# A change to a kernel

A Trainium2 kernel in Tile. Each change is traced through the code before it is run; then its result is given, and at the end why.

## The inputs

From the reference program:

~~~python
D_MODEL = 1024
BATCH = 1
SEQ = 1024
DEPTH = 1
ATT_HEADS = 8
ATT_KV_HEADS = 2
ATT_HEAD_DIM = 64
ATT_GROUP = ATT_HEADS // ATT_KV_HEADS
WINDOW = 128
ATT_BLOCK = 128
RET_HEADS = 4
RET_KEY_DIM = 128
RET_VAL_DIM = 256
RET_CHUNK = 128
D_FF = -(-8 * D_MODEL // (3 * 256)) * 256
EPS = 1e-6
ATT_Q_W = ATT_HEADS * ATT_HEAD_DIM
ATT_KV_W = ATT_KV_HEADS * ATT_HEAD_DIM
RET_QK_W = RET_HEADS * RET_KEY_DIM
RET_V_W = RET_HEADS * RET_VAL_DIM
IN_WIDTHS = (ATT_Q_W, ATT_KV_W, ATT_KV_W, RET_QK_W, RET_QK_W, RET_V_W, RET_V_W, D_MODEL, D_MODEL)
D_IN = sum(IN_WIDTHS)
HEAD_DIM = 64
D_MIX = D_MODEL
D_ATTN = D_MIX // 2
D_SGU = D_MIX - D_ATTN
N_ATTN_HEADS = D_ATTN // HEAD_DIM
N_SGU_GROUPS = D_SGU // HEAD_DIM
SGU_GROUP_DIM = D_SGU // N_SGU_GROUPS
D_IN_PROJ = 3 * D_ATTN + 2 * D_SGU
DILATED_BRANCHES = ((128, 1), (512, 4), (2048, 16))
SGU_CHUNK = 128
D_FF_2 = 4 * D_MODEL
N_REL_BUCKETS = 32
REL_MAX_DISTANCE = 1024
RMS_EPS = 1e-6
LN_EPS = 1e-5
NEG_INF = -1e30
def setup_inputs(seed=0):
    out = dict(first_inputs(seed))
    for name, value in second_inputs(seed + 1).items():
        if name != "x":
            out[name + "_2"] = value
    return out
def setup_inputs(seed=0):
    import zlib
    import numpy as np
    out = dict(_drawn_inputs(seed))
    spreads = {}
    factors = {'norm_mix': 2.763,
     'att_sinks': 28.688,
     'ret_gn_gain': 6.773,
     'norm_ffn': 3.451,
     'sgu_ln_b_2': 5.431}
    for name, (base, spread) in spreads.items():
        noise = np.random.default_rng([zlib.crc32(name.encode()), seed]).standard_normal(out[name].shape)
        drawn = base * np.exp(spread * noise) if base else spread * noise
        out[name] = __import__('jax').numpy.asarray(drawn.astype(out[name].dtype))
    for name, factor in factors.items():
        out[name] = (out[name] * factor).astype(out[name].dtype)
    return out
~~~

## The kernel

This version passes the check below. Parts that the changes do not touch are left out, as marked.

~~~python
from collections import deque
from contextlib import ExitStack
import numpy as np
import concourse.bass as bass
import concourse.tile as tile
from concourse import mybir
from concourse._compat import with_exitstack
F32 = mybir.dt.float32
F32R = mybir.dt.float32r
AF = mybir.ActivationFunctionType
ALU = mybir.AluOpType
PSUM = bass.MemoryType.PSUM
DRAM = bass.MemoryType.DRAM
P = 128
D = 1024
SEQ = 1024
NT = SEQ // P
DFF = 2816
DFF2 = 4096
EPS = 1e-6
LN_EPS = 1e-5
BIG = 3.0e38
# ... lines 23 to 30 stand in the diff
L_BIAS = L_CLS + L_BAND
def _constants():
    c = {}
    ident = np.eye(P, dtype=np.float32)
    j = np.arange(P)[:, None].astype(np.float64)
    i = np.arange(P)[None, :].astype(np.float64)
    dect, dq = [], []
    for h in range(4):
        lg = RET_LOG_G[h]
        dect.append(np.where(i >= j, np.exp(-lg * (j + 1.0)), 0.0) * 128.0 ** -0.5)
# ... lines 41 to 48 left out
    c["c_alibi"] = np.concatenate(
        [np.where(ok, -8.0 * slopes[h] * dist, -8.0e30) for h in range(8)], axis=1
    ).astype(np.float32)
    def bucket(rel):
# ... lines 53 to 56 left out
        return np.where(rel > 0, 16, 0) + np.where(n < 8, n, large)
# ... lines 58 to 73 left out
class Act:
    def __init__(self, k, name, nkt):
        self.k, self.name, self.nkt = k, name, nkt
        self.t = {}
        self.missing = set()
    def expect(self, tiles):
        self.missing |= set(tiles)
    def ensure(self, tiles):
        while self.missing & set(tiles):
            self.k.pump()
    def pair(self, kp, half):
        if (kp, half) not in self.t:
            self.t[(kp, half)] = (
                self.k.S(f"{self.name}h{kp}_{half}", [P, 2, 512], F32R),
                self.k.S(f"{self.name}l{kp}_{half}", [P, 2, 512], F32R),
            )
        return self.t[(kp, half)]
    def half(self, kt, half):
        self.ensure(range(4 * half, 4 * half + 4))
        h, l = self.t[(kt // 2, half)]
        return h[:, kt % 2, :], l[:, kt % 2, :]
    def tok(self, kt, t):
        self.ensure([t])
# ... lines 97 to 105 stand in the diff
        self.tc, self.nc, self.a = tc, tc.nc, a
        self.cp = ctx.enter_context(tc.tile_pool(name="cp", bufs=1))
        self.sp = ctx.enter_context(tc.tile_pool(name="sp", bufs=self.NS))
        self.rp = ctx.enter_context(tc.tile_pool(name="rp", bufs=2))
        self.hp = ctx.enter_context(tc.tile_pool(name="hp", bufs=6))
        self.mp = ctx.enter_context(tc.tile_pool(name="mp", bufs=24))
        self.pm = ctx.enter_context(tc.tile_pool(name="pm", bufs=4, space=PSUM))
        self.pt = ctx.enter_context(tc.tile_pool(name="pt", bufs=3, space=PSUM))
        self.pv = ctx.enter_context(tc.tile_pool(name="pv", bufs=1, space=PSUM))
        self.dp = ctx.enter_context(tc.tile_pool(name="dp", bufs=1, space=DRAM))
        self.n = 0
        self.pend, self.act = deque(), []
        self.chunks, self.pieces = [], []
# ... lines 119 to 121 left out
        self.ahead = 1
        self.mid_pump = True
        self.oldest, self.most = False, 99
        self.late, self.open = [], set()
        self.new = 1
        self.low = self.nc.vector
    def nm(self, s):
        self.n += 1
        return f"{s}_{self.n}"
    def S(self, name, shape=(P, 1024), dt=F32):
        return self.sp.tile(list(shape), dt, tag="s", name=self.nm(name))
    def H(self, name, shape=(P, 512), dt=F32):
        return self.hp.tile(list(shape), dt, tag="h", name=self.nm(name))
    def M(self, name, n):
        return self.mp.tile([P, 8], F32, tag="m", name=self.nm(name))[:, :n]
    def PM(self, name):
        return self.pm.tile([P, 512], F32, tag="mm", name=self.nm(name))
    def PS(self, name):
        return self.PM(name)
    def PT(self, name):
        return self.pt.tile([P, 4, P], F32, tag="tp", name=self.nm(name))
    def PV(self, name):
        return self.pv.tile([P, 512], F32, tag="pv", name=self.nm(name))
    def pump(self, new=None):
        old = list(self.act)
        if self.oldest:
            for g in old:
                self._step(g)
            old = []
        for _ in range(self.new if new is None else new):
            if not self.pend or len(self.act) >= self.most:
                break
            g = self.pend.popleft()
            self.act.append(g)
            self._step(g)
        for g in reversed(old):
            self._step(g)
# ... lines 159 to 169 left out
    def add_piece(self, key, ck, shape, src):
        def emit(r):
            hi = self.S("wh", shape, F32R)
            lo = self.S("wl", shape, F32R)
# ... lines 174 to 180 left out
    def split(self, hi, lo, s, late=False):
        self.nc.scalar.copy(hi, s)
        def rest():
            e.tensor_tensor(lo, s, hi.bitcast(F32), ALU.subtract)
        e = self.low
        if late:
            self.late.append(rest)
        else:
            rest()
    def flush(self, n=None):
        n = len(self.late) if n is None else n
        ops, self.late = self.late[:n], self.late[n:]
        for op in ops:
            op()
# ... lines 195 to 203 left out
    def split_next(self):
        key, ck, emit = self.pieces[self.n_split]
# ... lines 206 to 219 left out
    def tick(self):
        n = len(self.late)
        for _ in range(2):
            if self.n_split < len(self.pieces) and self.n_split - self.n_used < self.ahead:
                self.split_next()
        self.flush(n)
    def get(self, key):
        while key not in self.ready:
            self.flush()
            self.split_next()
        if key in self.open:
            self.flush()
        self.n_used += 1
        return self.ready.pop(key)
# ... lines 234 to 239 left out
        for u, key in enumerate(keys):
# ... lines 241 to 243 left out
    def t2_chunk(self, wa, ca, wb, cb, keys):
        def load(s):
            return lambda r: r.rearrange("p (k s c) -> p k s c", k=8, s=2)[:, :, s, :]
        va = wa[:, ca : ca + P].rearrange("(k p) c -> p k c", p=P)
        vb = wb[:, cb : cb + P].rearrange("(k p) c -> p k c", p=P)
        ck = self.add_chunk([(load(0), va), (load(1), vb)])
        for u, key in enumerate(keys):
# ... lines 251 to 256 left out
        for u, key in enumerate(keys):
# ... lines 258 to 260 left out
    def s_chunks(self, specs):
# ... lines 262 to 280 left out
        for i in range(len(specs)):
            for n in ((2, 5, 1, 3, 6) if i == 0 else (1, 3, 6)):
                put(i, n)
            nxt = i + 1 < len(specs)
# ... lines 285 to 293 left out
    def s_emits(self, view, form):
# ... lines 295 to 298 left out
        def fin(src):
            t = self.S("ws", [P, 2, 4, P], F32R)
            self.split(form(t[:, 0]), form(t[:, 1]), src, late=True)
            return t[:, 0], t[:, 1]
        def comb(key, f):
            def e(r):
                tmp[key] = t = form(self.H("tc", [P, 4, P]))
# ... lines 306 to 308 left out
        sub = lambda o, x, y: nc.vector.tensor_tensor(o, x, y, ALU.subtract)
# ... lines 310 to 316 left out
            4: comb("t4", lambda r, t: sub(t, blk(r, 1, 0), tmp["t2"])),
        }
    def d_chunks(self, w, k0, m, key, order):
        nc = self.nc
        view = lambda r: r[:, : 512 * m].rearrange("p (k c) -> p k c", k=m)
        apart = order.index(2) < order.index(6)
        ck = {(kh, ch): self.add_chunk([self.w_cols(w, k0 + m * kh, m, 512 * ch, 512)])
              for kh, ch in ((0, 0), (0, 1), (1, 1), (1, 0))[: 3 if apart else 4]}
        at = {1: (0, 0), 3: (1, 1), 7: (0, 1), 2: (0, 0) if apart else (1, 0)}
        tmp, own = {}, {}
        sub = lambda o, x, y: nc.gpsimd.tensor_tensor(o, x, y, ALU.subtract)
        nj = (m + 1) // 2
        def piece(p, j):
            ks = slice(2 * j, min(2 * j + 2, m))
            n = ks.stop - ks.start
            def blk(kh, ch):
                if ck[kh, ch] not in self.raw:
                    self.flush()
                    self.load_raw(ck[kh, ch])
                return view(self.raw[ck[kh, ch]])[:, ks, :]
            def t1():
                tmp[j] = self.S("wt", [P, n, 512])
                sub(tmp[j], blk(0, 1), blk(0, 0))
            def emit(r):
                if apart and p == order[0] and j == 0:
                    for i in range(nj):
                        r0, k = (k0 + m + 2 * i) * P, min(2, m - 2 * i)
                        own[i] = self.S("wr", [P, k, 512])
                        nc.sync.dma_start(own[i], w[r0 : r0 + k * P, 0:512].rearrange("(k p) c -> p k c", p=P))
                if p == 2 and apart:
                    t1()
                elif p == 6:
                    sub(tmp[j], blk(1, 1), tmp[j])
                elif p == 3:
                    sub(blk(0, 1), blk(1, 1), blk(0, 1))
                src = (tmp[j] if p in (5, 6) or p == 4 and not apart else own[j] if p == 4 or p == 2 and apart
                       else view(r)[:, ks, :])
                hi = self.S("wh", [P, n, 512], F32R)
                lo = self.S("wl", [P, n, 512], F32R)
                self.split(hi, lo, src, late=True)
                if apart and p == 6:
                    def t4(t=tmp.pop(j)):
                        sub(own[j], own[j], t)
                    self.late.append(t4)
                elif not apart and p == 1:
                    t1()
                elif not apart and p == 2:
                    sub(tmp[j], src, tmp[j])
                if p == 4:
                    (own if apart else tmp).pop(j)
                return hi, lo
            self.add_emit(f"{key}:{p}_{j}", ck[at[p]] if p in at else None, emit)
        for p in order:
            for j in range(nj):
                piece(p, j)
    def upgrade(self, X, S):
        nc = self.nc
        add = lambda o, x, y: nc.vector.tensor_tensor(o, x, y, ALU.add)
        sub = lambda o, x, y: nc.vector.tensor_tensor(o, x, y, ALU.subtract)
        while X.missing:
            yield
        late = []
        def put(i, kp, t):
            hi, lo = self.S(f"S{i}h", [P, 2, 512], F32R), self.S(f"S{i}l", [P, 2, 512], F32R)
            nc.scalar.copy(hi, t)
            S.t[(i, kp)] = (hi, lo)
            late.append((lo, t, hi.bitcast(F32)))
# ... lines 384 to 416 left out
        S.ready = True
    def s_group(self, ps, w, ops, first):
        nc = self.nc
        hi, lo = w
        for i, (xh, xl) in enumerate(ops):
# ... lines 422 to 424 left out
    def s_run(self, X, S, pairs, at={}):
# ... lines 426 to 428 left out
        A = lambda kh, th: [X.half(4 * kh + i, th) for i in range(4)]
# ... lines 430 to 494 left out
    def t_group(self, ps, w, X, half, kts, cs=0):
        nc = self.nc
        hi, lo = w
        n = len(kts)
        for i, kt in enumerate(kts):
            xh, xl = X.half(kt, half)
            wh, wl = hi[:, kt, cs : cs + P], lo[:, kt, cs : cs + P]
# ... lines 502 to 506 left out
    def t_unit(self, w, X, evac, kts=range(8)):
        for half in range(2):
# ... lines 509 to 513 left out
    def m_group(self, ps, X, t, ws, mid=None):
        nc = self.nc
        n = len(ws)
        for i, (kt, wh, wl) in enumerate(ws):
            xh, xl = X.tok(kt, t)
            nc.tensor.matmul(ps, xh, wh, start=(i == 0), stop=False)
            nc.tensor.matmul(ps, xh, wl, start=False, stop=False)
            nc.tensor.matmul(ps, xl, wh, start=False, stop=(i == n - 1))
            if n == 8 and i == 3 and self.mid_pump:
                self.pump()
                if mid is not None:
                    mid()
# ... lines 526 to 539 left out
    def to_feat(self, xn, X, t):
        X.missing.discard(t)
        self._to_feat(xn, X, t)
    def _to_feat(self, xn, X, t):
        nc = self.nc
        for q in range(2):
            tp = self.PT("tp")
            for s in range(4):
                kt = 4 * q + s
# ... lines 549 to 558 left out
    def norm_chain(self, xt, t, g_bc, X):
        nc = self.nc
        xn = self.S("xn")
        ssq = self.M("ssq", 1)
        nc.scalar.activation(xn, xt, AF.Square, accum_out=ssq)
        r = yield from self.rstd(ssq, 1, 1.0 / D, EPS)
        nc.vector.scalar_tensor_tensor(xn, xt, r, g_bc, op0=ALU.mult, op1=ALU.mult)
# ... lines 566 to 571 left out
    def plan(self):
        a = self.a
        w_in = a["w_in"][0]
        def m_full(w, c0, key):
            for c in range(2):
                self.m_chunk(w, 4 * c, 4, c0, 512, [f"{key}_{2 * c}", f"{key}_{2 * c + 1}"])
        for c in range(2):
            m_full(w_in, O_RV + 512 * c, f"rv{c}")
# ... lines 580 to 586 left out
        for c in range(2):
# ... lines 588 to 592 left out
            for u in range(2):
                def src(hi, lo, r, u=u):
                    return hi, lo, r.rearrange("p (k c) -> p k c", k=4)[:, :, u * 256 : u * 256 + 256]
                self.add_piece(f"ao{2 * c + u}", ck, [P, 4, 256], src)
        self.d_chunks(a["w_ret_o"][0], 0, 4, "ro", ORD_R)
        self.d_chunks(a["w_out"][0], 0, 4, "wo", ORD_O)
# ... lines 599 to 604 left out
        self.s_chunks(specs)
        self.dchunks = [(0, 3), (6, 4), (14, 4)]
        for k0, m in self.dchunks:
            self.d_chunks(a["w_down"][0], k0, m, f"d{k0}", ORD_D)
        w2 = a["w_in_2"][0]
        m_full(w2, 1024, "v")
        m_full(w2, 2048, "zv")
# ... lines 612 to 619 stand in the diff
        self.s_chunks(specs)
        self.echunks = [(8 * c, 4) for c in range(4)]
        for k0, m in self.echunks:
            self.d_chunks(a["w_ff2_2"][0], k0, m, f"e{k0}", ORD_E)
    def run(self):
        nc, a = self.nc, self.a
        self.plan()
        dp = self.dp
# ... lines 628 to 631 left out
        X = Act(self, "X", 8)
        X.expect(range(NT))
        xin = a["x"][0]
        g_mix = None
        for t in range(NT):
            xt = self.S("xt")
            nc.sync.dma_start(xt, xin[t * P : (t + 1) * P, :])
            if t == 0:
                g_mix = self.bcast("gmix", a["norm_mix"][0])
            self.pend.append(self.norm_chain(xt, t, g_mix, X))
# ... lines 642 to 644 left out
        for step in "100s01s010ss":
            if step == "s":
                self.split_next()
                self.flush()
            else:
                self.pump(int(step))
        rv_d = dp.tile([SEQ, 1024], F32, name="rv_d")
        for c in range(2):
            ws = [self.get(f"rv{c}_{s}") for s in range(4)]
            wl = [(kt, ws[kt // 2][0][:, kt % 2, :], ws[kt // 2][1][:, kt % 2, :]) for kt in range(8)]
            for t in range(NT):
# ... lines 656 to 662 left out
                vt = self.H("vt")
# ... lines 664 to 684 left out
        tp = self.PT("tp")
        nc.tensor.transpose(tp[:, 0, 0:8], self.gnr, self.ident[0:8, 0:8])
        nc.vector.tensor_scalar(self.gn2, tp[:, 0, 0:8], 0.5, None, op0=ALU.mult)
    def block1(self, X, XS):
        nc, a, dp = self.nc, self.a, self.dp
# ... lines 690 to 741 left out
        self.ahead = 4
# ... lines 743 to 747 left out
        self.ahead = 1
# ... lines 749 to 765 left out
        self.ret_chunks, self.ret_heads, rows = 32, 4, {}
# ... lines 767 to 787 left out
        self.mid_rows = rows
# ... lines 789 to 791 left out
        self.a_ok = lambda k0, p: self.ret_heads <= (2 if p == 1 else 0) if k0 == 0 else left[0] <= {1: 12, 2: 8}.get(p, 0)
# ... lines 793 to 799 left out
        for i in range(8):
# ... lines 801 to 803 left out
            for half in range(2):
                sl = slice(512 * half, 512 * half + 512)
# ... lines 806 to 819 left out
        self.ahead = WR
# ... lines 821 to 823 left out
        def gate_load():
            if finals:
                i, th = finals.popleft()
                t, sl = self.S("gm", [P, 2, 512]), slice(512 * th, 512 * th + 512)
# ... lines 828 to 830 left out
        def ro_evac(p, s, ps):
            th, ch = self.OUT[p]
# ... lines 833 to 852 left out
        for t in range(NT):
            xt = self.S("xt")
            nc.sync.dma_start(xt, xin[t * P : (t + 1) * P, :])
            res.append(xt)
        def wo_evac(p, s, ps):
            th, ch = self.OUT[p]
            t = 4 * th + s
            sl = res[t][:, 512 * ch : 512 * ch + 512]
# ... lines 861 to 864 left out
        self.ahead = WO
        self.d_run("wo", 8, 4, ORD_O, wo_evac)
        self.ffn1(X2, x1_d)
    def ffn1(self, X, x1_d):
        nc, a, dp = self.nc, self.a, self.dp
# ... lines 870 to 887 left out
        self.ahead = 3
        S = Act(self, "S", 0)
        self.pend.append(self.upgrade(X, S))
        for half in range(2):
# ... lines 892 to 897 left out
        def gate_ev(i):
            def ev(th, c, ps, add):
                t = self.S("sg", [P, 2, 512]) if (i + c, 1 - th) not in sg else sg[i + c, 1 - th][1]
                sl = t[:, th, :]
# ... lines 902 to 908 left out
        def up_ev(i):
            def ev(th, c, ps, add):
                sl, t = sg[i + c, th]
# ... lines 912 to 925 left out
        self.ahead = 3
# ... lines 927 to 935 left out
        x2_d = [dp.tile([P, 1024], F32, name=f"x2_d{t}") for t in range(NT)]
# ... lines 937 to 939 left out
        self.ahead, self.a_ahead = WD, AD
# ... lines 941 to 943 left out
        xn = {}
        def turn(t):
            while t not in xn:
                self.pump()
            self.to_feat(xn.pop(t), Z, t)
        for ci, (k0, m) in enumerate(self.dchunks):
# ... lines 950 to 953 left out
            def evac(p, s, ps):
                th, ch = self.OUT[p]
                t = 4 * th + s
                sl = res[t][:, 512 * ch : 512 * ch + 512]
                nc.vector.tensor_tensor(sl, ps, sl, ALU.add)
                if last:
                    if p == 6:
                        self.a_ahead = AL
                    if p in (2, 4):
                        self.pend.append(self.final_chain(res[t], t, gf, gm, x2_d[t], xn))
                    if p == 4 and s > 1:
                        turn(s - 2)
                elif p in (7, 4):
                    self.a_load()
            self.d_run(f"d{k0}", k0, m, ORD_D, evac)
        v_d = dp.tile([SEQ, 512], F32, name="v_d")
        self.oldest, self.most = True, 2
        self.ahead = 1
# ... lines 972 to 978 left out
        self.oldest, self.most = False, 99
        self.block2(Z, x2_d, v_d)
    def v_group(self, Z, t, wl, v_d, mid):
        nc = self.nc
        ps = self.PM("v")
        self.m_group(ps, Z, t, wl, mid)
        self.tick()
        vt = self.H("vt")
# ... lines 987 to 991 left out
    OUT = {1: (0, 0), 5: (1, 1), 6: (0, 1), 3: (0, 1), 7: (1, 1), 2: (0, 0), 4: (1, 0)}
    def d_queue(self, mid_d, chunks, orders):
        self.mid_d, self.mid_rows, self.a_ready = mid_d, {}, {}
        self.a_todo = deque((k0, m, p, j) for (k0, m), o in zip(chunks, orders) for p in o for j in range((m + 1) // 2))
        self.a_rows = deque(k0 + (i + m * (o[0] == 2)) % (2 * m) for (k0, m), o in zip(chunks, orders) for i in range(2 * m))
        self.a_tmp, self.a_done, self.a_used, self.a_ahead = {}, 0, 0, AR
        self.a_ok = lambda k0, p: True
    def a_load(self, n=1):
        for _ in range(n):
# ... lines 1001 to 1004 left out
    def a_split(self, force=False, s=0):
        if not self.a_todo:
            return
        nc = self.nc
        k0, m, p, j = self.a_todo[0]
        if not force and self.a_done - self.a_used >= self.a_ahead - s % 2 * 2:
            return
        need = [k0 + b + i for b in ((0,) if p in (1, 6, 7) else (m,) if p in (2, 4) else (0, m))
                for i in range(2 * j, min(2 * j + 2, m))]
        while not self.a_ok(k0, p) or any(i not in self.mid_rows for i in need):
            if not force:
                return
            self.pump()
        self.a_todo.popleft()
        self.a_done += 1
        n = min(2, m - 2 * j)
        hi, lo = self.S("midh", [P, n, 512], F32R), self.S("midl", [P, n, 512], F32R)
        if p == 5:
            self.a_tmp[j] = self.S("mt", [P, n, 512])
        for i in range(n):
            r0, r1 = self.mid_rows.get(k0 + 2 * j + i), self.mid_rows.get(k0 + m + 2 * j + i)
            (a11, a21), (a12, a22) = ((r[:, 0:512], r[:, 512:1024]) if r is not None else (None, None) for r in (r0, r1))
            t = self.a_tmp[j][:, i, :] if p in (5, 6, 3) else None
            e = nc.vector if p in S_DVE and self.mid_d is None else nc.gpsimd
            if p == 5:
                e.tensor_tensor(t, a21, a22, ALU.add)
            elif p == 6:
                e.tensor_tensor(t, t, a11, ALU.subtract)
            elif p == 3:
                e.tensor_tensor(t, a12, t, ALU.subtract)
            elif p == 7:
                e.tensor_tensor(a21, a11, a21, ALU.subtract)
            self.split(hi[:, i, :], lo[:, i, :], {1: a11, 7: a21, 2: a12, 4: a22}.get(p, t), late=True)
            if p == 7:
                del self.mid_rows[k0 + 2 * j + i]
            if p == 4:
                del self.mid_rows[k0 + m + 2 * j + i]
        if p == 3:
            del self.a_tmp[j]
        self.a_ready[k0, p, j] = hi, lo
    def d_first(self):
        m = self.a_todo[0][1]
        self.a_load(m)
        for _ in range((m + 1) // 2):
            yield
            yield
# ... lines 1051 to 1089 stand in the diff
        ssq = self.M("ssq", 1)
        nc.scalar.activation(xn, xt, AF.Square, accum_out=ssq)
        r = yield from self.rstd(ssq, 1, 1.0 / D, EPS)
        nc.vector.scalar_tensor_tensor(xt, xt, r, gf, op0=ALU.mult, op1=ALU.mult)
        nc.sync.dma_start(x2_d, xt)
        yield
        ssq = self.M("ssq", 1)
        nc.scalar.activation(xn, xt, AF.Square, accum_out=ssq)
        r = yield from self.rstd(ssq, 1, 1.0 / D, EPS)
        nc.vector.scalar_tensor_tensor(xn, xt, r, gm, op0=ALU.mult, op1=ALU.mult)
        done[t] = xn
    def query_operand(self):
        nc = self.nc
        q = {}
        def put(h, ps):
            q[h] = t = self.S("qst", [P, 2, 512], F32R)
            for s in range(2):
                pr = slice(64 * s, 64 * s + 64)
                nc.scalar.copy(t[pr, s, :], ps[pr, :])
            for s in range(2):
                pr, po = slice(64 * s, 64 * s + 64), slice(64 - 64 * s, 128 - 64 * s)
                nc.vector.tensor_tensor(t[po, s, :], ps[pr, :], t[pr, s, :].bitcast(F32), ALU.subtract)
        return q, put
    def key_operand(self):
        nc = self.nc
        k = [self.S("kst", dt=F32R) for _ in range(3)]
        def put(h, ps):
            sl = slice(512 * h, 512 * h + 512)
            for s in range(2):
                pr = slice(64 * s, 64 * s + 64)
                nc.scalar.copy(k[s][pr, sl], ps[pr, :])
            for s in range(2):
                pr, po = slice(64 * s, 64 * s + 64), slice(64 - 64 * s, 128 - 64 * s)
                nc.vector.tensor_tensor(k[2][pr, sl], ps[pr, :], k[s][pr, sl].bitcast(F32), ALU.subtract)
                nc.scalar.copy(k[s][po, sl], ps[pr, :])
# ... lines 1125 to 1132 left out
        nc.tensor.matmul(ps, t[pr, s, qc], k[2][pr, kc], start=False, stop=True, skip_group_check=True)
    def att1_quad(self, n, u, aq, ak, av, att):
# ... lines 1135 to 1137 left out
        k0 = max(0, (n - 1) * P)
# ... lines 1139 to 1145 left out
        for s in range(2):
            for j in range(2):
# ... lines 1148 to 1151 left out
                nc.scalar.activation(z[:, x, :nk], z[:, x, :nk], AF.Exp, bias=nm[:, x : x + 1], scale=-1.0,
                                     accum_out=den[:, x : x + 1])
# ... lines 1154 to 1179 left out
        at = self.H("at", [P, 2, 2, 64])
# ... lines 1181 to 1184 left out
        tp = self.PM("tq").rearrange("p (a b) -> p a b", b=P)
        for j in range(2):
            nc.tensor.transpose(tp[:, j, :], at[:, j].rearrange("p s d -> p (s d)"), self.ident)
        hi, lo = att.pair(u, n // 4)
# ... lines 1189 to 1196 left out
    def retention(self, h, qd, kT, rg_d, rows):
# ... lines 1198 to 1229 left out
                nc.tensor.matmul(po, qd[:, cs], st["S"], start=False, stop=True)
# ... lines 1231 to 1236 left out
                    nc.vector.scalar_tensor_tensor(new, st["S"], gc, kv, op0=ALU.mult, op1=ALU.add)
# ... lines 1238 to 1244 left out
        def finish():
# ... lines 1246 to 1257 left out
            for half in range(2):
                for f in range(2):
# ... lines 1260 to 1262 left out
                    sl = slice(512 * half, 512 * half + 512)
# ... lines 1264 to 1269 left out
    def bias_build(self):
        nc, a, dp = self.nc, self.a, self.dp
# ... lines 1272 to 1278 left out
        for lo, hi in ((0, L_CLS), (L_CLS, L_BIAS)):
# ... lines 1280 to 1287 left out
    def bias_load(self, off, n, name, heads=range(8)):
        d2 = self.bias_d
        per = 1024 // n
        tiles = []
# ... lines 1292 to 1299 left out
    def block2(self, Z, x2_d, v_d):
        nc, a, dp = self.nc, self.a, self.dp
        self.ahead = 2
        pieces = self.pieces8
        zv = [self.S("zv", [P, 2, 512]) for _ in range(4)]
        mv = self.mp.tile([P, 8, 2], F32, tag="mv", name="lnmv", bufs=4)
        wl = pieces("zv")
# ... lines 1307 to 1331 left out
        sgu_d = [dp.tile([P, 1024], F32, name=f"sgu_d{i}") for i in range(4)]
        for t in range(NT):
            self.pend.append(self.sgu_tile(t, zv, mv, r, ln, wsT, bT, mix_d))
        self.ahead = 1
        qs, ks = [], []
# ... lines 1337 to 1340 left out
        for i in range(4):
            mx = self.S("mix")
            nc.sync.dma_start(mx, mix_d[i])
            def gate(h, ps):
                g = self.H("g")
                nc.scalar.activation(g, ps, AF.Gelu_apprx_tanh)
                nc.vector.tensor_tensor(g, g, mx[:, 512 * h : 512 * h + 512], ALU.mult)
                nc.sync.dma_start(sgu_d[i][:, 512 * h : 512 * h + 512], g)
            self.t_unit(self.get(f"zu{i}"), Z, gate)
# ... lines 1350 to 1355 left out
        cls_d = dp.tile([SEQ, 2, 264], F32, name="cls_d")
        cls = [self.dil_quad("c", (c, qb), u, qs, ks, vc, cb, cls_d)
               for u in range(2) for qb in range(2) for c in range(4)]
        for i in range(2):
            k, put = self.key_operand()
            ks.append(k)
            self.t_unit(self.get(f"k{i}"), Z, put)
        w = [self.get(f"k{i}") for i in (2, 3)]
        self.ahead = 0
        puts = []
        for i in range(2):
            k, put = self.key_operand()
            ks.append(k)
            puts.append(put)
        for half in range(2):
            if half == 1:
                vc_load(0)
                cb += self.bias_load(0, 384, "cb", range(4))
                self.pend.extend(cls)
            for i in range(2):
                ps = self.PM("mm")
                self.t_group(ps, w[i], Z, half, range(8))
                puts[i](half, ps)
                if half == 1 and i == 0:
                    for c in range(1, 4):
                        vc_load(c)
# ... lines 1382 to 1390 stand in the diff
            nc.sync.dma_start(vb[m // 2][0 : hi - lo, m % 2, :], v_d[lo:hi, :])
# ... lines 1392 to 1462 stand in the diff
        nc.vector.tensor_tensor(ssq, sq[:, t, 0:1], sq[:, t, 1:2], ALU.add)
        r = yield from self.rstd(ssq, 1, 1.0 / D, EPS)
        nc.vector.scalar_tensor_tensor(y, y, r, gpo, op0=ALU.mult, op1=ALU.mult)
        nc.vector.tensor_tensor(xt, xt, y, ALU.add)
        nc.sync.dma_start(x3_d, xt)
        yield
        ssq = self.M("ssq", 1)
        nc.scalar.activation(y, xt, AF.Square, accum_out=ssq)
        r = yield from self.rstd(ssq, 1, 1.0 / D, EPS)
        nc.vector.scalar_tensor_tensor(y, xt, r, gpf, op0=ALU.mult, op1=ALU.mult)
        done[t] = y
    def ffn2(self, X, x3_d, turns):
        nc, a, dp = self.nc, self.a, self.dp
        mid_d = [dp.tile([P, 1024], F32, name=f"mid2_d{i}") for i in range(DFF2 // P)]
        def relu2(i, th, ps, add):
            f = self.H("f")
            src = ps
            if add is not None:
# ... lines 1481 to 1483 left out
            nc.scalar.activation(f, f, AF.Square)
            nc.sync.dma_start(mid_d[i][:, 512 * th : 512 * th + 512], f)
        self.ahead = 2
        S = Act(self, "S", 0)
        self.pend.append(self.upgrade(X, S))
        w = {}
        for half in range(2):
            for i in range(4):
                if half == 0:
                    w[i] = self.get(f"f{i}")
                ps = self.PM("f")
                self.t_group(ps, w[i], X, half, range(8))
                self.tick()
# ... lines 1497 to 1502 left out
        self.ahead = 3
# ... lines 1504 to 1508 left out
        self.ahead, self.a_ahead = WE, AE
        X.t.clear()
        S.t.clear()
        ys = [self.S("y2") for _ in range(NT)]
        for ci, (k0, m) in enumerate(self.echunks):
            last = ci == len(self.echunks) - 1
            if last:
                gpo = self.bcast("gpo2", a["g_post_ffn_2"][0])
            sq, yg, xs = {}, {}, {}
            def evac(p, s, ps):
                th, ch = self.OUT[p]
                t = 4 * th + s
                sl = ys[t][:, 512 * ch : 512 * ch + 512]
                if ci == 0 and p in (ORD_E[0], 5, 6, 4):
                    nc.scalar.copy(sl, ps)
                else:
                    nc.vector.tensor_tensor(sl, ps, sl, ALU.add)
                if p in (7, 4) and not last:
                    self.a_load()
                if last and p == 6:
                    self.a_ahead = AL
                if last and p in (3, 7):
                    xs[t] = self.S("x3")
                    nc.sync.dma_start(xs[t], x3_d[t])
                    sq[t] = q = self.M("osq", 2)
                    nc.scalar.activation(self.H("junk"), sl, AF.Square, accum_out=q[:, 0:1])
                    nc.gpsimd.tensor_scalar(q[:, 0:1], q[:, 0:1], 1.0 / D, EPS, op0=ALU.mult, op1=ALU.add)
                    yg[t] = self.S("yg")
                    nc.gpsimd.tensor_tensor(yg[t][:, 512 * ch : 512 * ch + 512], sl, gpo[:, 512 * ch : 512 * ch + 512], ALU.mult)
                if last and p in (2, 4):
                    nc.scalar.activation(self.H("junk"), sl, AF.Square, accum_out=sq[t][:, 1:2])
                    nc.vector.tensor_tensor(yg[t][:, 512 * ch : 512 * ch + 512], sl, gpo[:, 512 * ch : 512 * ch + 512], ALU.mult)
                    self.pend.append(self.out_chain(yg.pop(t), xs.pop(t), t, sq[t]))
            self.d_run(f"e{k0}", k0, m, ORD_E, evac)
        self.drain()
    def out_chain(self, yg, xt, t, sq):
        nc = self.nc
        r = yield from self.rstd(sq[:, 1:2], 1, 1.0 / D, sq[:, 0:1])
        for ch in range(2):
            sl = slice(512 * ch, 512 * ch + 512)
            if ch == 1 and t < 6:
                nc.scalar.activation(yg[:, sl], yg[:, sl], AF.Copy, scale=r)
                nc.gpsimd.tensor_tensor(yg[:, sl], yg[:, sl], xt[:, sl], ALU.add)
            else:
                nc.vector.scalar_tensor_tensor(yg[:, sl], yg[:, sl], r, xt[:, sl], op0=ALU.mult, op1=ALU.add)
            nc.sync.dma_start(self.a["out"][0][t * P : (t + 1) * P, sl], yg[:, sl])
    def sgu_tile(self, t, zv, mv, r, ln, wsT, bT, mix_d):
        nc = self.nc
        z = zv[t // 2][:, t % 2, :]
        nc.vector.tensor_scalar(z, z, mv[:, t, 0:1], r[:, t : t + 1], op0=ALU.subtract, op1=ALU.mult)
        nc.gpsimd.tensor_tensor(z, z, ln[:, 0, :], ALU.mult)
        nc.gpsimd.tensor_tensor(z, z, ln[:, 1, :], ALU.add)
        yield
        yield
        ps = self.PM("sgu").rearrange("p (k t) -> p k t", k=4)
        for g in range(8):
            pr = slice(64 * (g % 2), 64 * (g % 2) + 64)
            nc.tensor.matmul(ps[pr, g // 2, :], z[:, 64 * g : 64 * g + 64], wsT[:, g, :], start=True, stop=True)
# ... lines 1567 to 1588 stand in the diff
            q0, k0, step, nk, b0 = c + 512 * qb, c, 4, 256, 128 - 128 * qb
            segs = [(0, P, vt[c][:, 0, :]), (P, P, vt[c][:, 1, :])]
            co = self.H("co", [P, 264])
        else:
            n = where
            lo, hi = max(0, P * n - 64), min(SEQ, P * n + 192)
            q0, k0, step, nk, b0 = n * P, lo, 1, hi - lo, lo - (P * n - 64)
            segs = []
            for m in (n, n + 1):
                a0, a1 = max(0, P * m - 64), min(SEQ, P * m + 64)
                segs.append((a0 - lo, a1 - a0, vt[m // 2][0 : a1 - a0, m % 2, :]))
            x2 = self.S("xc", [P, 2, 264])
            nc.sync.dma_start(x2[:, 0, :], cls_d[n * P : n * P + P, u, :])
            co = x2[:, 1, :]
        sc = [self.PS("sc") for _ in range(2)]
        for j in range(2):
            for s in range(2):
                self.score(sc[s][:, 256 * j : 256 * j + nk], qs[2 * u + j], ks[2 * u + j], s, q0, k0, step, nk)
        z = self.S("z", [P, 4, 256])
        for s in range(2):
            for j in range(2):
                h, x = 4 * u + 2 * j + s, 2 * j + s
                nmc = co[:, 256 + x : 257 + x]
                nc.vector.tensor_tensor_reduce(
                    out=z[:, x, :nk], in0=sc[s][:, 256 * j : 256 * j + nk], in1=bias[h][:, b0 : b0 + nk], scale=-0.125,
                    scalar=BIG, op0=ALU.add, op1=ALU.min, accum_out=nmc)
                nc.scalar.activation(z[:, x, :nk], z[:, x, :nk], AF.Exp, bias=nmc, scale=-1.0,
                                     accum_out=co[:, 260 + x : 261 + x])
        yield
        pT = self.S("pT", [P, 8, P])
        for g in range(2):
            tp = self.PT("tp")
            for x in range(2):
                for e, (o, w, _) in enumerate(segs):
# ... lines 1623 to 1628 left out
            else:
                for e, (o, w, _) in enumerate(segs):
                    src = tp.rearrange("p (x e) q -> p x e q", e=2)[0:w, :, e, :]
                    dst = pT[:, 4 * g : 4 * g + 4, :].rearrange("p (x e) q -> p x e q", e=2)[0:w, :, e, :]
                    if g == 0:
                        nc.scalar.copy(dst, src)
                    else:
                        nc.vector.tensor_copy(dst, src)
        yield
        pv = self.PV("pv")
# ... lines 1639 to 1644 left out
        if kind == "c":
            nc.sync.dma_start(cls_d.rearrange("(j r) u c -> r j u c", r=4)[c, P * qb : P * qb + P, u, :], co)
            return
        d, e = (self.mp.tile([P, 2, 4], F32, tag="d2", name=self.nm("d2"), bufs=6) for _ in range(2))
        mn, rc = self.M("mn", 4), self.M("rc", 4)
        nc.vector.tensor_tensor(mn, x2[:, 0, 256:260], x2[:, 1, 256:260], ALU.min)
        nc.vector.tensor_tensor(d, mn[:, None, :].to_broadcast([P, 2, 4]), x2[:, :, 256:260], ALU.subtract)
        nc.scalar.activation(e, d, AF.Exp)
        yield
        nc.vector.tensor_tensor(d, e, x2[:, :, 260:264], ALU.mult)
        nc.vector.tensor_tensor(rc, d[:, 0, :], d[:, 1, :], ALU.add)
        nc.vector.reciprocal(rc, rc)
        nc.gpsimd.tensor_tensor(e, e, rc[:, None, :].to_broadcast([P, 2, 4]), ALU.mult)
        for i in range(2):
            v = x2[:, i, 0:256].rearrange("p (h d) -> p h d", d=64)
            nc.gpsimd.tensor_tensor(v, v, e[:, i, :, None].to_broadcast([P, 4, 64]), ALU.mult)
        nc.gpsimd.tensor_tensor(co[:, 0:256], co[:, 0:256], x2[:, 0, 0:256], ALU.add)
        yield
        yield
        yield
# ... lines 1665 to 1675 stand in the diff
        Kern(ctx, tc, args).run()
_INS = ['x', 'norm_mix', 'w_in', 'att_sinks', 'ret_gn_gain', 'w_att_o', 'w_ret_o', 'w_out', 'norm_ffn', 'w_gate',
        'w_up', 'w_down', 'final_norm', 'g_pre_mix_2', 'w_in_2', 'sgu_ln_g_2', 'sgu_ln_b_2', 'sgu_w_2', 'sgu_b_2',
        'w_out_2', 'g_post_mix_2', 'g_pre_ffn_2', 'w_ff1_2', 'w_ff2_2', 'g_post_ffn_2', 'rel_bias_2']
_OUT = (1, 1024, 1024)
def kernel(**inputs):
    import concourse.bacc as _bacc
# ... lines 1683 to 1687 left out
    for name, arr in data.items():
        arrays[f"in_{name}_dram"] = arr
        args[name] = nc.dram_tensor(f"in_{name}_dram", arr.shape, mybir.dt.from_np(arr.dtype), kind="ExternalInput").ap()
    args["out"] = nc.dram_tensor("out_0_dram", _OUT, F32, kind="ExternalOutput").ap()
# ... lines 1692 to 1695 left out
~~~

## The check

Each version is built for the chip and then run in the instruction-level simulator with its race detector on. The run must end, and the outputs must be finite and agree with the reference within bounds. A version can fail by a data race, a semaphore race, a deadlock, NaN or inf, wrong values, a read of memory that it has not written, or a refusal by the build. The simulator fills memory that was never written with NaN and refuses most reads of bytes that still belong to an earlier tile. Tile gives a tile its slot at its first write; tiles of one tag take their slots in the order in which the code first writes them, while other ready work may be reordered; a deadlock over slots is found when the kernel is built. The race detector takes semaphore waits and drains, with what follows from them, as order. Queue order serves between TensorE's matmuls and transposes, except in the row-tile case below; on another engine it does not order a compute instruction's write after an earlier compute instruction's read, whatever the distance. It also counts as data races, when nothing orders them, two engines on one PSUM bank and 32-partition quadrant, reads included; two matmuls from different row tiles of one tiling mode into one bank and quadrant; and two Pool instructions in which different Q7 cores both read or both write the same 16 partitions, the cores being counted from each operand's start partition. A wait on an engine's compute instruction covers its earlier compute instructions. Most reads of SBUF or PSUM bytes last written under another tensor's name are refused, padding included.

## Change 1, to the kernel above

~~~diff
--- before.py
+++ after.py
@@ -23,8 +23,10 @@
 O_AQ, O_AK, O_AV, O_RQ, O_RK, O_RV, O_RG, O_GA, O_GR = 0, 512, 640, 768, 1280, 1792, 2816, 3840, 4864
 RET_LOG_G = np.log(1.0 - np.exp2(-5.0 - np.arange(4, dtype=np.float64)))
 ORD_R, ORD_O, ORD_D, ORD_E = (1, 2, 5, 6, 3, 7, 4), (1, 2, 5, 6, 3, 7, 4), (1, 5, 6, 3, 2, 7, 4), (1, 5, 6, 3, 2, 7, 4)
+ORD_P = (2, 1, 5, 6, 3, 7, 4)
 S_DVE = (5,3)
 FL = 8
+WP = 3
 WAO, WR, WO, WD, WE, AR, AD, AE, AL = 2, 2, 2, 2, 2, 4, 4, 4, 4
 L_CLS = 512
 L_BAND = 384
@@ -97,9 +99,6 @@
         h, l = self.t[(kt // 2, t // 4)]
         o = (t % 4) * P
         return h[:, kt % 2, o : o + P], l[:, kt % 2, o : o + P]
-class MixAct(Act):
-    def ensure(self, tiles):
-        super().ensure([x for t in tiles for x in (t, ("s", t))])
 class Kern:
     NS = 43
     def __init__(self, ctx, tc, a):
@@ -612,8 +611,7 @@
         for nm, c0 in (("q", 0), ("zu", 1536), ("k", 512)):
             for i in range(2):
                 self.t_chunk(w2, c0 + 256 * i, [f"{nm}{2 * i}", f"{nm}{2 * i + 1}"])
-        for ch in range(2):
-            m_full(a["w_out_2"][0], 512 * ch, f"wp{ch}")
+        self.d_chunks(a["w_out_2"][0], 0, 4, "wp", ORD_P)
         for i in range(2):
             self.t_chunk(a["w_ff1_2"][0], 256 * i, [f"f{2 * i}", f"f{2 * i + 1}"])
         specs = [(f"F{i}", a["w_ff1_2"][0], P * i, P * i + P) for i in range(4, DFF2 // P, 2)]
@@ -1051,39 +1049,40 @@
             self.a_split(True)
         self.flush()
     def d_run(self, key, k0, m, order, evac, feat=False):
-        nc = self.nc
-        nj = (m + 1) // 2
         acc = {}
         for p in order:
-            while (k0, p, nj - 1) not in self.a_ready:
-                self.a_split(True)
+            ops = self.d_ops(key, k0, m, p)
+            if p in (5, 2):
+                acc[p] = [self.PT("db").rearrange("p a b -> p (a b)") for _ in range(3)] + [self.PV("db")]
+            elif p == 1:
+                acc[p] = [self.PM("da") for _ in range(4)]
+            else:
+                acc[p] = acc[5 if p == 3 else 1]
+            for s in range(4):
+                self.d_tile(acc[p][s], s, ops, m, p, feat)
+                evac(p, s, acc[p][s])
+                self.pump()
+    def d_ops(self, key, k0, m, p):
+        nj = (m + 1) // 2
+        while (k0, p, nj - 1) not in self.a_ready:
+            self.a_split(True)
+        self.flush()
+        self.a_used += nj
+        return [self.a_ready.pop((k0, p, j)) for j in range(nj)], [self.get(f"{key}:{p}_{j}") for j in range(nj)]
+    def d_tile(self, ps, s, ops, m, p, feat=False):
+        nc = self.nc
+        for kt in range(m):
+            (xh, xl), (wh, wl) = ((z[:, kt % 2] for z in q[kt // 2]) for q in ops)
+            if feat:
+                xh, xl, wh, wl = wh, wl, xh, xl
+            xh, xl = xh[:, P * s : P * s + P], xl[:, P * s : P * s + P]
+            nc.tensor.matmul(ps, xh, wh, start=(kt == 0 and p in (1, 5, 2)), stop=False, skip_group_check=True)
+            nc.tensor.matmul(ps, xh, wl, start=False, stop=False, skip_group_check=True)
+            nc.tensor.matmul(ps, xl, wh, start=False, stop=(kt == m - 1), skip_group_check=True)
+        if self.late:
             self.flush()
-            A = [self.a_ready.pop((k0, p, j)) for j in range(nj)]
-            self.a_used += nj
-            W = [self.get(f"{key}:{p}_{j}") for j in range(nj)]
-            if p == 1 or p == order[0]:
-                acc = [self.PM("da") for _ in range(4)]
-                acc1 = acc
-            elif p in (5, 2):
-                acc = [self.PT("db").rearrange("p a b -> p (a b)") for _ in range(3)] + [self.PV("db")]
-                acc5 = acc
-            else:
-                acc = acc5 if p == 3 else acc1
-            for s in range(4):
-                for kt in range(m):
-                    (xh, xl), (wh, wl) = ((z[:, kt % 2] for z in q[kt // 2]) for q in (A, W))
-                    if feat:
-                        xh, xl, wh, wl = wh, wl, xh, xl
-                    xh, xl = xh[:, P * s : P * s + P], xl[:, P * s : P * s + P]
-                    nc.tensor.matmul(acc[s], xh, wh, start=(kt == 0 and p in (1, 5, 2)), stop=False, skip_group_check=True)
-                    nc.tensor.matmul(acc[s], xh, wl, start=False, stop=False, skip_group_check=True)
-                    nc.tensor.matmul(acc[s], xl, wh, start=False, stop=(kt == m - 1), skip_group_check=True)
-                if self.late:
-                    self.flush()
-                self.tick()
-                self.a_split(s=s)
-                evac(p, s, acc[s])
-                self.pump()
+        self.tick()
+        self.a_split(s=s)
     def final_chain(self, xt, t, gf, gm, x2_d, done):
         nc = self.nc
         xn = self.S("xn")
@@ -1382,9 +1381,8 @@
                 self.pump()
         w.clear()
         cb += self.bias_load(0, 384, "cb", range(4, 8))
-        MX = MixAct(self, "mx", 8)
-        MX.expect(range(NT))
-        MX.expect(("s", t) for t in range(NT))
+        rows = {i: self.S("mx") for i in range(4)}
+        mixed = set()
         vb = [self.S("vb", [P, 2, 512]) for _ in range(5)]
         for m in range(9):
             lo, hi = max(0, P * m - 64), min(SEQ, P * m + 64)
@@ -1392,71 +1390,63 @@
         bb = self.bias_load(L_CLS, 256, "bb")
         while self.pend:
             self.pump()
-        ys = []
+        self.d_queue(None, [(0, 4)], [ORD_P])
+        self.mid_rows = rows
+        self.a_ok = lambda k0, p: p == 2 or all((1, n) in mixed for n in range(4 if p == 1 else 8))
+        ys = [self.S("y") for _ in range(NT)]
         sq = self.mp.tile([P, 8, 2], F32, tag="mv", name="msq", bufs=4)
-        def wp_group(t, ch, wl):
-            if ch == 0:
-                ys.append(self.S("y"))
-            ps = self.PM("wp")
-            self.m_group(ps, MX, t, wl)
-            if ch == 0 or t >= 5:
-                self.tick()
+        x3_d = [dp.tile([P, 1024], F32, name=f"x3_d{t}") for t in range(NT)]
+        X3 = Act(self, "h3", 8)
+        X3.expect(range(NT))
+        xs, xn = {}, {}
+        def turn(t):
+            while t not in xn:
+                self.pump()
+            self.to_feat(xn.pop(t), X3, t)
+        def wp_evac(p, s, ps):
+            th, ch = self.OUT[p]
+            t = 4 * th + s
             sl = ys[t][:, 512 * ch : 512 * ch + 512]
-            nc.scalar.copy(sl, ps)
-            nc.scalar.activation(self.H("junk"), sl, AF.Square, accum_out=sq[:, t, ch : ch + 1])
+            if p in (2, 5, 6, 4):
+                nc.scalar.copy(sl, ps)
+            else:
+                nc.vector.tensor_tensor(sl, ps, sl, ALU.add)
+            if p in (1, 7):
+                xs[t] = self.S("x2")
+                nc.sync.dma_start(xs[t], x2_d[t])
+            if p in (1, 3, 7, 4):
+                nc.scalar.activation(self.H("junk"), sl, AF.Square, accum_out=sq[:, t, ch : ch + 1])
+            if p in (3, 4):
+                self.pend.append(self.post_chain(ys[t], xs.pop(t), t, sq, gpo, gpf, x3_d[t], xn))
+            if p == 4:
+                turn(s)
         FIRST = 12
         self.low = nc.gpsimd
-        wl = None
         for u in range(2):
             for n in range(NT):
-                self.pend.append(self.dil_quad("b", n, u, qs, ks, vb, bb, cls_d, MX))
+                self.pend.append(self.dil_quad("b", n, u, qs, ks, vb, bb, cls_d, rows, mixed))
                 self.pump()
                 i = NT * u + n
-                if i == 7:
-                    self.pend.append(self.sgu_in(0, sgu_d, MX))
-                if i in (5, 7, 9, 11):
+                if i == 6:
+                    for k in range(4):
+                        rows[4 + k] = self.S("sgr")
+                        nc.sync.dma_start(rows[4 + k], sgu_d[k])
+                if i in (8, 10):
+                    self.a_split(True)
                     self.ahead += 1
                     self.tick()
                 if i >= FIRST:
                     if i == FIRST:
-                        wl = pieces("wp0")
-                    self.ahead = 0
-                    wp_group(i - FIRST, 0, wl)
-                if i == 13:
-                    self.pend.append(self.sgu_in(1, sgu_d, MX))
+                        ops = self.d_ops("wp", 0, 4, 2)
+                        self.ahead = WP
+                    ps = self.PM("wp")
+                    self.d_tile(ps, i - FIRST, ops, 4, 2)
+                    wp_evac(2, i - FIRST, ps)
         gpo = self.bcast("gpo", a["g_post_mix_2"][0])
         gpf = self.bcast("gpf", a["g_pre_ffn_2"][0])
-        x3_d = [dp.tile([P, 1024], F32, name=f"x3_d{t}") for t in range(NT)]
-        xs = []
-        X3 = Act(self, "h3", 8)
-        X3.expect(range(NT))
-        self.ahead = 2
         self.low = nc.vector
-        xn = {}
-        LAG = 2
-        def turn(t):
-            while t not in xn:
-                self.pump()
-            self.to_feat(xn.pop(t), X3, t)
-        self.oldest, self.most = True, 2
-        for ch in range(2):
-            if ch == 1:
-                wl = pieces("wp1")
-            for t in range(NT):
-                if ch == 0 and t < 2 * NT - FIRST:
-                    continue
-                if ch == 1:
-                    xt = self.S("x2")
-                    nc.sync.dma_start(xt, x2_d[t])
-                    xs.append(xt)
-                wp_group(t, ch, wl)
-                if ch == 1:
-                    self.pend.append(self.post_chain(ys[t], xs[t], t, sq, gpo, gpf, x3_d[t], xn))
-                    if t >= LAG:
-                        turn(t - LAG)
-                    self.pump()
-        self.oldest, self.most = False, 99
-        self.ffn2(X3, x3_d, [lambda t=t: turn(t) for t in range(NT - LAG, NT)])
+        self.d_run("wp", 0, 4, ORD_P[1:], wp_evac)
+        self.ffn2(X3, x3_d, [lambda t=t: turn(t) for t in range(4, NT)])
     def post_chain(self, y, xt, t, sq, gpo, gpf, x3_d, done):
         nc = self.nc
         ssq = self.M("ssq", 1)
@@ -1567,22 +1557,7 @@
         m = self.H("mx", [P, 4, P])
         nc.vector.tensor_tensor(m, ps, bT, ALU.add)
         nc.sync.dma_start(mix_d[:, :, t * P : t * P + P].rearrange("k p t -> p k t"), m)
-    def sgu_in(self, half, sgu_d, MX):
-        def load(i):
-            r = self.H("sgr")
-            self.nc.sync.dma_start(r, sgu_d[i][:, 512 * half : 512 * half + 512])
-            return r
-        nxt = load(0)
-        yield
-        for i in range(4):
-            r, nxt = nxt, (load(i + 1) if i < 3 else None)
-            yield
-            hi, lo = MX.pair(2 + i // 2, half)
-            self.flush()
-            self.split(hi[:, i % 2, :], lo[:, i % 2, :], r, late=True)
-        self.flush()
-        MX.missing -= {("s", 4 * half + t) for t in range(4)}
-    def dil_quad(self, kind, where, u, qs, ks, vt, bias, cls_d, MX=None):
+    def dil_quad(self, kind, where, u, qs, ks, vt, bias, cls_d, rows=None, mixed=None):
         nc = self.nc
         if kind == "c":
             c, qb = where
@@ -1665,11 +1640,9 @@
         tp = self.PM("tq").rearrange("p (a b) -> p a b", b=P)
         for j in range(2):
             nc.tensor.transpose(tp[:, j, :], co[:, P * j : P * j + P], self.ident)
-        hi, lo = (z[:, :, (n % 4) * P : (n % 4) * P + P] for z in MX.pair(u, n // 4))
-        nc.scalar.copy(hi, tp[:, 0:2, :])
-        nc.vector.tensor_tensor(lo, tp[:, 0:2, :], hi.bitcast(F32), ALU.subtract)
-        if u == 1:
-            MX.missing.discard(n)
+        for j in range(2):
+            (nc.scalar.copy if j == 0 else nc.vector.tensor_copy)(rows[2 * u + j][:, P * n : P * n + P], tp[:, j, :])
+        mixed.add((u, n))
 @with_exitstack
 def kernel_body(ctx: ExitStack, tc: tile.TileContext, args: dict):
     with tc.manual_schedule():
~~~

### Trace

1. The diff, in order.
- Constants: `ORD_P = (2, 1, 5, 6, 3, 7, 4)` and `WP = 3`.
- `MixAct` goes.
- Plan: `w_out_2` becomes `d_chunks(..., 0, 4, "wp", ORD_P)`, a seven-product scheme.
- `d_run` splits into `d_run`, `d_ops` and `d_tile`, with banks from `PM`, `PT` and `PV`.
- `block2`: the `MX` pairs give way to `rows` (8 S tiles), `d_queue`, `a_ok`, all `ys` up front, `wp_evac`, and product 2 run inside the last four quads.
- `sgu_in` goes; `dil_quad` writes `rows` and `mixed`.

2. `d_chunks` with product 2 first. `apart` is 0 < 3, true. At piece 2_0, `p == order[0] and j == 0` loads `own[0]` and `own[1]` from rows 512 on; `t1()` writes `tmp[0]`; `src` is `own[0]`. Piece 2_1 writes `tmp[1]`. `at[2]` and `at[1]` are both (0,0), so the first four pieces name the chunks as ORD_R would. Product 5 reads `tmp` after it is written, and product 3 rewrites block (0,1) before product 7 reads it. This closes on values.

3. The algebra of `d_run`. `acc[1]` takes products 1, 6, 7, 4 and `acc[5]` takes 5, 3; product 2 starts its own bank. `wp_evac` copies for 2, 5, 6, 4 and adds for 1, 3, 7. With `OUT`: C11 = P2 then +P1; C12 = U2 then +(P5+P3); C22 = P5 then +U3; C21 = U3+P4. `ORD_D` keeps the same choices as the old code. Right.

4. Does the A operand exist when read? Product 2 needs `rows[4..7]`, loaded at i = 6 and split at i = 8 and 10. Product 1 waits until (1,0..3) are in `mixed`; each (0,n) quad starts eight pumps earlier. `gpo` is used only for p in (3,4), after its assignment. Both `sq` columns precede `post_chain`. No early read.

5. Slots of tag "s": are 43 enough? `NS = 43`. A "b" quad has seven segments (six yields). `xc` lives through all seven; `z` from segment 1 to 2; `pT` from 2 to 3. After pump i, live quad tiles are six `xc` (i-5..i), one `z`, one `pT`: 8. `pump` steps the new quad before the old ones.

6. At i = 6: q is 6 tiles (4 operands, 2 halves, less half 0 of the u = 0 operands, which ended with quad 3's scores), k is 12 (4 × 3), `vb` 5, `bb` 2 (1024//256 = 4 heads per tile; its allocation is not printed, S is assumed), `rows` 0 and 1, quads 8, the four `sgr`: 39. Quad 7 takes `xc` (40); its scores then end the u = 0 operands still live, freeing 8 before `z`. Fits.

7. At i = 8, `a_split(True)` takes 2 and piece 2_0 takes 5 (`own` 2, `tmp`, `wh`, `wl`); at i = 10 the same calls take 2 and 3. That is 12. After pump 10: q 4, k 6, `vb` 5, `bb` 1, `rows` 2, `sgr` 4, quads 8 = 30, plus 12 = 42. At i = 11, `xc` makes 43; quad 11 is the last reader of query half 0, so two go before `z` (42); then `pT` 43. It just fits.

8. At i = 12, after the pump: q 2, k 6, `vb` 4 (`vb[0]` ended with quad 9's product), `bb` 1, `rows` 2 (2 and 3 are first written by quad 8 at pump 14), `sgr` 4, quads 8, plus 12 = 39. `d_ops` takes both product-2 pieces, so `n_split - n_used` is 0. Then `self.ahead = WP` and the `tick()` in `d_tile` splits 1_0 and 1_1, two tiles each: 43. `wp_evac` next first writes `ys[0]`: the 44th.

9. Can reordered work free slots? Candidates needing no new S tile: quad 7's finish (frees its `xc`, writes only `rows` 0 and 1), and quad 11's pv (frees `pT` and `vb[1]`, last used by n = 3). Three slots go, in first-write order, to `ys[0]`, `xc` of quad 13 and `z` of quad 13. Full again at 43. Next in order is `pT` of quad 12.

10. What could free that one?
- `z` of quad 12 is ended by the transposes whose result goes into `pT` 12 itself.
- Quad 8's `xc` ends only after writing `rows[2]`, which is later in the S order.
- A and W of product 2 (8 tiles) are read until s = 3 at i = 15. The `PM` order is ps0, sc13 ×2, tq7, ps1, sc14 ×2, tq8, ps2, with four slots. ps1 waits on `ys[1]`, sc14 on `z` 14, and tq8 on `rows[2]`: all four are held, so ps2 is not reached.
- k and the last q tiles end with quad 15's scores, behind the same `PM` slots.
- `own` and `tmp` end at products 4 and 6; the pieces of product 1 end in `d_run`.
Nothing remains that can run.

11. Does a small error in the count save it? If `bb` sat elsewhere, `pT` 12 would fit, then free its slot. But the next `tick` (difference 2 < 3) splits 5_0 for two more, then come `ys[1]`, `xc` 14, `z` 14, `pT` 13 and `rows` 2 and 3. In code order, before quad 15's scores, the need reaches about 50 against 43. A correction of one or two tiles is not enough.

12. Is the same count kind to the old code? At i = 14, with quads 8 to 12 finished by the extra pumps in `ensure` and `m_group`, it held q 2, k 6, `vb` 2, `bb` 1, u = 0 pairs 4, SGU half-0 pairs 4, the u = 1 pairs 4, quads 3 at most, the `wp0` weights 8, and three `ys` at most: 37. The old second `sgu_in`, started at pump 14, took its pairs only after the quad-15 scores. Consistent with 43.

13. Other risks: `tensor_copy` from PSUM into SBUF rows is legal on VectorE; the new DMAs touch SBUF and DRAM only. These are minor beside step 10. The forecast is that slot waits close a cycle around i = 12 to 14, found as the kernel is built. The remaining doubt lies in lines 159 to 219 and `bias_load`, which are left out.

Verdict before the run: it deadlocks (chance of passing: 14 in 100).

### Result

The version deadlocked.

~~~text
DeadlockException: Deadlock detected!
Tile z_2566_14883 (needed by I-14884, InstCustomDveAnt from kernel.py::1587) is waiting for a slot of tag 's' of pool 'sp' (bufs=43); all of that tag's slots are held by bb_2265_13422, kst_2210_13115, kst_2211_13116, kst_2212_13117, kst_2213_13118, kst_2214_13119, kst_2215_13120, midh_2477_14485, midh_2510_14628, midl_2478_14486, midl_2511_14629, mx_2255_13402, mx_2256_13403, qst_2155_12639, qst_2161_12703, sgr_2447_14349, sgr_2448_14351, sgr_2449_14353, sgr_2450_14355, vb_2261_13408, vb_2262_13409, vb_2263_13410, wh_2482_14495, wh_2513_14634, wh_2542_14780, wh_2544_14783, wh_2561_14867, wl_24 [cut]
Tile sc_2578_14951 (needed by I-14953, InstMatmult from kernel.py::1131) is waiting for a slot of tag 'mm' of pool 'pm' (bufs=4); all of that tag's slots are held by sc_2564_14873, sc_2565_14874, tq_2575_14929, wp_2576_14934.
If the tiles on a line above must be live at the same time, raise bufs= for their tag or give some of them another tag.
  line 1665, in kernel: with tile.TileContext(nc) as tc:
~~~

## Trying a fix

Steps 8 and 11 found it: `self.ahead = WP` adds pieces `wh_2542`, `wh_2544` and `wh_2561` before quad 15 ends q and k, so `z_2566` finds 43 slots full (list cut) and `sc_2578` four banks. Prefetch must wait; product 1 must not hold four `mm` banks before the last `tq`.

~~~diff
--- before.py
+++ after.py
@@ -27,5 +27,5 @@
 S_DVE = (5,3)
 FL = 8
-WP = 3
+WP = 2
 WAO, WR, WO, WD, WE, AR, AD, AE, AL = 2, 2, 2, 2, 2, 4, 4, 4, 4
 L_CLS = 512
@@ -1393,5 +1393,5 @@
         self.d_queue(None, [(0, 4)], [ORD_P])
         self.mid_rows = rows
-        self.a_ok = lambda k0, p: p == 2 or all((1, n) in mixed for n in range(4 if p == 1 else 8))
+        self.a_ok = lambda k0, p: p == 2 or all((1, n) in mixed for n in range(NT))
         ys = [self.S("y") for _ in range(NT)]
         sq = self.mp.tile([P, 8, 2], F32, tag="mv", name="msq", bufs=4)
@@ -1421,5 +1421,5 @@
             if p == 4:
                 turn(s)
-        FIRST = 12
+        FIRST = 13
         self.low = nc.gpsimd
         for u in range(2):
@@ -1439,8 +1439,13 @@
                     if i == FIRST:
                         ops = self.d_ops("wp", 0, 4, 2)
-                        self.ahead = WP
+                        self.ahead = 0
                     ps = self.PM("wp")
                     self.d_tile(ps, i - FIRST, ops, 4, 2)
                     wp_evac(2, i - FIRST, ps)
+        self.ahead = WP
+        for s in range(2 * NT - FIRST, 4):
+            ps = self.PM("wp")
+            self.d_tile(ps, s, ops, 4, 2)
+            wp_evac(2, s, ps)
         gpo = self.bcast("gpo", a["g_post_mix_2"][0])
         gpf = self.bcast("gpf", a["g_pre_ffn_2"][0])
~~~

With no prefetch and three interleaved tiles, pump 15 peaks at 43. Quad 15 finishes at pump 21, formerly after `da` took all four banks; the stricter `a_ok` finishes it first. Product 5 then peaks near 43 with `WP = 2`, if `gpo` and `gpf` are S tiles, which is likely. The margins are nil, but TensorE can run ahead and free operands. Left-out lines and untested later values or races remain the risk. Chance of passing: 77 in 100.

The patched version passed the check.

The pass confirms that the patch as a whole removes the slot cycle; it was not run on a chip. It does not prove the `mm` hazard with `da`, the S placement of `gpo` and `gpf`, or the need for any one hunk. It gives up one interleaved product-2 tile, the early prefetch, and the overlap of quads 12 to 15 with product 1. By count of the `mm` banks, waiting for five quads would do; `range(NT)` waits for eight.

## Why change 1 failed

The deciding rule is the one the message states: a tile whose tag has no free slot waits, and a cycle of such waits fails the build. Before the change, the last quads ran with `self.ahead = 0`, so `tick()` split nothing beyond the `wp0` weights. Step 12's count of 37, below 43, has no prefetched piece in it. After it, quad 14's scores keep two `mm` banks until `z_2566` has a slot, while quad 15's scores, which end the last q and k tiles, wait for a bank.

On a chip. The build stops while the instructions are being ordered, so no program exists and nothing reaches a chip.

The trace in hindsight. Steps 8 and 11 decided it, and the forecast of a deadlock held.
- Step 7, "plus 12 = 42", is one too many, without effect: the low half of 2_1 is `late=True` and is first written by the flush in `d_ops` at i = 12.
- Step 8, "the 44th", is false. The low halves of 1_0 and 1_1 are late too, so 39 + 2 + 1 makes 42.
- Step 9, "Three slots go", is false for `ys[0]`, which already had the 42nd. "Full again at 43" is false too: `pT` of quad 12 gets its slot. The tile that stuck was quad 14's z.
- Step 10, "`z` of quad 12 is ended by the transposes whose result goes into `pT` 12 itself", misleads: those transposes write PSUM `PT` first, so z frees before `pT` is written.
- Step 10, "Quad 8's `xc` ends only after writing `rows[2]`", is false: the transposes into the `tq` tile are its last readers, and `tq_2575` had its slot.
- Step 10, "ps1 waits on `ys[1]`" and "ps2 is not reached", are false: `wp_2576`, the third, holds a slot.
- Step 11, "for two more", is false before z: the low half of 5_0 comes later.

The message settles `bb` as a holder of tag `s`. No step counted the `mm` banks that product 1 holds against the last `tq`.

To carry over. When a change prefetches operands into a shared slot tag while other work still needs that tag, count the holders at each first write in code order. Count late-written halves separately, and check which PSUM slots the stalled consumers hold.
